# A change to a kernel

A Trainium2 kernel in Tile for eight cores. Each change is traced through the code before it is run; then its result is given, and at the end why.

## The inputs

From the reference program:

~~~python
D_MODEL = 1024
BATCH = 1
SEQ = 1024
DEPTH = 1
GRID_W = 64
CTX_LEN = 256
EPS = 1e-6
GLA_HEADS = 4
GLA_DK = D_MODEL // (2 * GLA_HEADS)
GLA_DV = D_MODEL // GLA_HEADS
GLA_WIDTH = GLA_HEADS * GLA_DV
GLA_RANK = 16
GLA_TAU = 16.0
GLA_CHUNK = 64
DIFF_DK = 64
DIFF_DV = 2 * DIFF_DK
DIFF_HEADS = D_MODEL // DIFF_DV
DIFF_WIDTH = DIFF_HEADS * DIFF_DV
Q_BLOCK = 128
ROPE_BASE = 10000.0
ROPE_AXIS_DIM = DIFF_DK // 2
IN_SIZES = (GLA_HEADS * GLA_DK, GLA_HEADS * GLA_DK, GLA_WIDTH, GLA_WIDTH, 2 * GLA_RANK,
            DIFF_HEADS * 2 * DIFF_DK, DIFF_HEADS * 2 * DIFF_DK, DIFF_WIDTH, DIFF_WIDTH,
            D_MODEL, D_MODEL)
IN_WIDTH = sum(IN_SIZES)
kernel_name = 'hybrid_gla_diffattn_gated_parallel_block'
_drawn_inputs = setup_float32
def setup_float32(seed: int = 0) -> dict:
    key = jax.random.key(0)
    ks = jax.random.split(key, 17)
    nrm = lambda k, shape, s: jax.random.normal(k, shape, jnp.float32) * s
    return {
        'x': nrm(ks[0], (BATCH, SEQ, D_MODEL), 1.0),
        'c': nrm(ks[1], (BATCH, D_MODEL), 1.0),
        'ctx': nrm(ks[2], (BATCH, CTX_LEN, D_MODEL), 1.0),
        'c_ctx': nrm(ks[3], (D_MODEL,), 1.0),
        'w_ada': nrm(ks[4], (DEPTH, D_MODEL, 3 * D_MODEL), D_MODEL ** -0.5),
        'b_ada': nrm(ks[5], (DEPTH, 3 * D_MODEL), 0.02),
        'w_in': nrm(ks[6], (DEPTH, D_MODEL, IN_WIDTH), D_MODEL ** -0.5),
        'gla_w_decay': nrm(ks[7], (DEPTH, 2, GLA_RANK, GLA_HEADS * GLA_DK), GLA_RANK ** -0.5),
        'gla_b_decay': nrm(ks[8], (DEPTH, 2, GLA_HEADS * GLA_DK), 0.1),
        'gla_norm': 1.0 + nrm(ks[9], (DEPTH, GLA_DV), 0.02),
        'diff_q_norm': 1.0 + nrm(ks[10], (DEPTH, DIFF_DK), 0.02),
        'diff_k_norm': 1.0 + nrm(ks[11], (DEPTH, DIFF_DK), 0.02),
        'diff_lambda': nrm(ks[12], (DEPTH, 4, DIFF_DK), 0.1),
        'diff_norm': 1.0 + nrm(ks[13], (DEPTH, DIFF_DV), 0.02),
        'w_br_gla': nrm(ks[14], (DEPTH, GLA_WIDTH, D_MODEL), GLA_WIDTH ** -0.5),
        'w_br_diff': nrm(ks[15], (DEPTH, DIFF_WIDTH, D_MODEL), DIFF_WIDTH ** -0.5),
        'w_out': nrm(ks[16], (DEPTH, D_MODEL, D_MODEL), D_MODEL ** -0.5),
    }
def setup_float32(seed=0):
    import zlib
    import numpy as np
    out = dict(_drawn_inputs(seed))
    spreads = {}
    factors = {'ctx': 2.682,
     'gla_b_decay': 4.365,
     'gla_norm': 8.0,
     'diff_q_norm': 8.0,
     'diff_k_norm': 8.0,
     'diff_lambda': 8.0,
     'diff_norm': 8.0}
    for name, (base, spread) in spreads.items():
        noise = np.random.default_rng([zlib.crc32(name.encode()), seed]).standard_normal(out[name].shape)
        drawn = base * np.exp(spread * noise) if base else spread * noise
        out[name] = __import__('jax').numpy.asarray(drawn.astype(out[name].dtype))
    for name, factor in factors.items():
        out[name] = (out[name] * factor).astype(out[name].dtype)
    return out
def setup_inputs():
    return {k: jnp.asarray(v).astype(jnp.bfloat16) for k, v in setup_float32(0).items()}
~~~

## The kernel

This version passes the check below.

~~~python
import contextlib
import math
import numpy as np
import ml_dtypes
import concourse.bass as bass
import concourse.tile as tile
from concourse import mybir
BF = mybir.dt.bfloat16
F32 = mybir.dt.float32
F32R = mybir.dt.float32r
F16 = mybir.dt.float16
AF = mybir.ActivationFunctionType
ALU = mybir.AluOpType
AX = mybir.AxisListType
ALL = ("core_a", "core_b", "hbm")
GROUPS = [list(range(8))]
EPS = 1e-6
LAM_INIT = 0.8 - 0.6 * math.exp(0.0)
def input_shard_spec():
    return {
        "w_ada": (None, None, ALL),
        "b_ada": (None, ALL),
        "gla_w_decay": (None, None, None, ("core_a", "core_b")),
        "gla_b_decay": (None, None, ("core_a", "core_b")),
        "gla_norm": (None, "hbm"),
        "ctx": (None, ALL, None),
    }
def _constants():
    p = np.arange(128)
    ident = np.eye(128, dtype=np.float32)
    d = p % 64
    inv = 10000.0 ** (-np.arange(0, 32, 2, dtype=np.float64) / 32)
    t = np.arange(1024)
    ang = np.where((d < 32)[:, None], (t // 64)[None, :], (t % 64)[None, :]) * inv[d % 16][:, None]
    cos, sin = np.cos(ang), np.sin(ang)
    rot = np.zeros((128, 128), np.float32)
    for o in range(128):
        if o % 32 < 16:
            rot[o + 16, o] = -1.0
        else:
            rot[o - 16, o] = 1.0
    blk = ((p[:, None] // 64) == (p[None, :] // 64)) / 64.0
    j = p[:, None]
    i = p[None, :]
    trif = np.concatenate([(j <= i) * 1.0 - (j <= 63), (j <= 63) * 1.0, np.ones((128, 1))], 1) / 16
    trib = np.concatenate([(j >= i) * 1.0 - (j >= 64), (j >= 64) * 1.0, np.ones((128, 1))], 1) / 16
    mf = (j <= i) * 1.0
    mb = (j >= i) * 1.0
    ones = np.ones((128, 128))
    cb = np.concatenate([ident, rot, blk, trif, trib, ones, mf, mb], 1).astype(ml_dtypes.bfloat16)
    cf = np.concatenate([cos, sin], 1).astype(np.float32)
    return cb, cf
def kernel(tc, ins, outs):
    nc = tc.nc
    out = outs[0]
    cb_np, cf_np = _constants()
    cb_d = nc.inline_tensor(cb_np, name="cb_tab")
    cf_d = nc.inline_tensor(cf_np, name="cf_tab")
    NB = cb_np.shape[1]
    pid = nc.sync.partition_id()
    w_in = ins["w_in"]
    col = lambda n: ins[n][:, :].flatten().rearrange("(p o) -> p o", o=1)
    es = contextlib.ExitStack()
    with es:
        P = es.enter_context(tc.sbuf_pool(name="persist", bufs=1))
        W2 = es.enter_context(tc.sbuf_pool(name="work2", bufs=2))
        PS = es.enter_context(tc.psum_pool(name="ps", bufs=1))
        nc.scalar.preload_act_table_set("natural_log_exp_and_others")
        def bank(dt=F32, shape=(128, 512)):
            return PS.tile(list(shape), dt, tag="mm", bufs=3, name="mm")
        SP = PS.tile([128, 2560], F32, name="SP")
        cb = P.tile([128, NB], BF, name="cb")
        cc = P.tile([16, 128], BF, name="cc")
        wada = P.tile([128, 8, 384], BF, name="wada", tag="tagD")
        bada = P.tile([128, 3], BF, name="bada")
        xown = P.tile([128, 1024], BF, name="xown", tag="xo")
        xctx = W2.tile([128, 1024], BF, name="xctx", tag="t2k", bufs=5)[0:32, :]
        nc.scalar.dma_start(out=cc[0:8, :], in_=ins["c"][:, :].flatten().rearrange("(k p) -> k p", p=128))
        nc.sync.dma_start(out=xown[:], in_=ins["x"][0, bass.ds(pid * 128, 128), :])
        nc.scalar.dma_start(out=cb[:, 0:128], in_=cb_d[:, 0:128])
        nc.sync.dma_start(out=xctx[:], in_=ins["ctx"][0, :, :])
        nc.scalar.dma_start(out=cc[8:16, :], in_=ins["c_ctx"][:].rearrange("(k p) -> k p", p=128))
        for hh in range(2):
            nc.sync.dma_start(out=wada[:, hh * 4:hh * 4 + 4, :], in_=ins["w_ada"][0, hh * 512:(hh + 1) * 512, :].rearrange("(k p) c -> p k c", p=128))
        nc.scalar.dma_start(out=bada[:], in_=ins["b_ada"][:, :].flatten().rearrange("(k p) -> p k", p=128))
        ident = cb[:, 0:128]
        blkm = cb[:, 256:384]
        trif = cb[:, 384:514]
        trib = cb[:, 514:644]
        ones = cb[:, 644:772]
        mskf = cb[:, 772:900]
        mskb = cb[:, 900:1028]
        cf = P.tile([128, 2048], F32, name="cf", tag="tagC")
        cosT, sinT = cf[:, 0:1024], cf[:, 1024:2048]
        bulk = []
        def bload(o, i):
            bulk.append(nc.sync.dma_start(out=o, in_=i))
        def wload(name, off, dyn=None, w=128):
            t = P.tile([128, 8, w], BF, name=name, tag=name)
            sl = slice(off, off + w) if dyn is None else bass.ds(dyn * 128 + off, w)
            bload(t[:], w_in[0, :, sl].rearrange("(k p) c -> p k c", p=128))
            return t
        gv_raw = P.tile([128, 4], BF, name="gv_raw")
        nc_ms = [P.tile([128, 512], F32R, name="kz"), P.tile([33, 1280], BF, name="lrT")]
        nc.vector.memset(nc_ms[0][:].bitcast(F32), 0.0)
        nc.vector.memset(nc_ms[1][32:33, :], 1.0)
        wdec = P.tile([33, 256], BF, name="wdec")
        lam_raw = P.tile([128, 256], BF, name="lam_raw")
        nc.vector.memset(wdec[:], 0.0)
        aload = lambda o, i: nc.gpsimd.dma_start(out=o, in_=i)
        sload = []
        for r in range(2):
            aload(gv_raw[r * 64:(r + 1) * 64, 0:1], col("diff_q_norm"))
            aload(gv_raw[r * 64:(r + 1) * 64, 1:2], col("diff_k_norm"))
        aload(gv_raw[:, 2:3], col("gla_norm"))
        aload(gv_raw[:, 3:4], col("diff_norm"))
        aload(lam_raw[:], ins["diff_lambda"][:, :, :].flatten().rearrange("(o c) -> o c", o=1).to_broadcast([128, 256]))
        aload(wdec[0:16, 0:128], ins["gla_w_decay"][0, 0, :, :])
        aload(wdec[16:32, 128:256], ins["gla_w_decay"][0, 1, :, :])
        aload(wdec[32:33, :], ins["gla_b_decay"][0, :, :].flatten().rearrange("(o c) -> o c", o=1))
        nc.sync.dma_start(out=cb[:, 128:NB], in_=cb_d[:, 128:NB])
        w_dq = wload("w_dq", 3104, pid)
        w_dk = wload("w_dk", 4128, pid)
        nfree = len(bulk)
        bload(cf[:], cf_d[:, :])
        w_lr = wload("w_lr", 3072, None, 32)
        wv = P.tile([128, 8, 256], BF, name="wv", tag="tagM")
        bload(wv[:, :, 128:256], w_in[0, :, bass.ds(pid * 128 + 5152, 128)].rearrange("(k p) c -> p k c", p=128))
        bload(wv[:, :, 0:128], w_in[0, :, bass.ds(pid * 128 + 1024, 128)].rearrange("(k p) c -> p k c", p=128))
        w_gk = wload("w_gk", 512, pid // 2)
        w_gq = wload("w_gq", 0, pid // 2)
        nwo = len(bulk) - 1
        w_gg = wload("w_gg", 2048, pid)
        w_dg = wload("w_dg", 6176, pid)
        w_mg = wload("w_mg", 7200, pid)
        w_md = wload("w_md", 8224, pid)
        wbg = P.tile([128, 8, 1024], BF, name="wbg", tag="wbg")
        bload(wbg[:], ins["w_br_gla"][0, :, :].rearrange("(k p) c -> p k c", p=128))
        epsc = P.tile([128, 3], F32, name="epsc")
        nc.vector.memset(epsc[:, 2:3], math.exp(-20.0))
        nc.vector.memset(epsc[:, 0:1], EPS)
        nc.vector.memset(epsc[:, 1:2], math.log(0.125))
        xs = [P.tile([128, 4, 160], F16, name=f"xs{hh}", tag=f"xs{hh}") for hh in range(2)]
        hraw = [P.tile([128, 8, 4, 160], F16, name=f"hraw{hh}", tag=f"tagA{hh}") for hh in range(2)]
        ssx = P.tile([128, 2], F32, name="ssx")
        nc.vector.memset(ssx[:], 1.0)
        sqa = W2.tile([128, 1024], BF, tag="t2k", name="sqa", bufs=5)
        sqb = W2.tile([128, 1024], BF, tag="t2k", name="sqb", bufs=5)
        nc.scalar.activation(out=sqa[:], in_=xown[:], func=AF.Square, accum_out=ssx[:, 0:1])
        nc.vector.tensor_tensor_reduce(out=sqb[0:32, :], in0=xctx[:], in1=xctx[:], scale=1.0, scalar=0.0, op0=ALU.mult, op1=ALU.add, accum_out=ssx[0:32, 1:2])
        nc.scalar.activation(out=ssx[:], in_=ssx[:], func=AF.Ln, scale=1.0 / 1024, bias=epsc[:, 0:1])
        nc.scalar.activation(out=ssx[:], in_=ssx[:], func=AF.Exp, scale=-0.5)
        dgx = P.tile([128, 128], F16, name="dgx")
        dgc = P.tile([32, 32], F16, name="dgc")
        nc.vector.tensor_scalar(out=dgx[:], in0=ident, scalar1=ssx[:, 0:1], scalar2=None, op0=ALU.mult)
        nc.vector.tensor_scalar(out=dgc[:], in0=ident[0:32, 0:32], scalar1=ssx[0:32, 1:2], scalar2=None, op0=ALU.mult)
        for hh in range(2):
            px = SP[:, hh * 1024:(hh + 1) * 1024]
            for kk in range(4):
                k = hh * 4 + kk
                o = kk * 128
                nc.tensor.matmul(px[:, o:o + 128], xown[:, k * 128:(k + 1) * 128], dgx[:], start=True, stop=True)
            for kk in range(4):
                k = hh * 4 + kk
                nc.tensor.matmul(px[:, 512 + kk * 32:512 + kk * 32 + 32], xctx[:, k * 128:(k + 1) * 128], dgc[:], start=True, stop=True)
            xcopy = nc.vector.tensor_copy(out=xs[hh][:, :, 0:128], in_=px[:, 0:512].rearrange("p (a b) -> p a b", b=128))
            nc.scalar.copy(out=xs[hh][:, :, 128:160], in_=px[:, 512:640].rearrange("p (a b) -> p a b", b=32))
        ccT_ps = bank(BF, (128, 16))
        nc.tensor.transpose(ccT_ps[:], cc[:], ident[0:16, 0:16])
        ccf = P.tile([128, 16], F32, name="ccf")
        nc.vector.tensor_copy(out=ccf[:], in_=ccT_ps[:])
        cce = P.tile([128, 16], F32, name="cce")
        nc.scalar.activation(out=cce[:], in_=ccf[:], func=AF.Exp, scale=-1.0)
        nc.vector.tensor_scalar(out=cce[:], in0=cce[:], scalar1=1.0, scalar2=None, op0=ALU.add)
        nc.vector.reciprocal(out=cce[:], in_=cce[:])
        sc = P.tile([128, 2, 8], BF, name="sc")
        nc.vector.tensor_tensor(out=sc[:].rearrange("p a b -> p (a b)"), in0=ccf[:], in1=cce[:], op=ALU.mult)
        mod_ps = bank(F32, (128, 3, 2))
        for jj in range(3):
            for k in range(8):
                nc.tensor.matmul(mod_ps[:, jj, :], wada[:, k, jj * 128:(jj + 1) * 128], sc[:, :, k], start=(k == 0), stop=(k == 7))
        badaf = P.tile([128, 3], F32, name="badaf")
        nc.vector.tensor_copy(out=badaf[:], in_=bada[:])
        mine = P.tile([128, 3, 2], F32, name="mine")
        mod = P.tile([128, 8, 6], F32, name="mod")
        for a in range(2):
            nc.vector.tensor_tensor(out=mine[:, :, a], in0=mod_ps[:, :, a], in1=badaf[:], op=ALU.add)
        with tc.collective(replica_groups=GROUPS, shared_outs=[hraw[0][:], mod[:], hraw[1][:]], sems=3) as c:
            gsem = lambda hh, rv: c.remote_dma_broadcast_einops(hraw[hh][:].rearrange("p r k c -> p r (k c)"), xs[hh][:].rearrange("p k c -> p (k c)"), remote_sem=rv, repeat="R p f -> S p R f")
            i0 = gsem(0, c.sems[0])
            gath = [c.last_trigger]
            i1 = c.remote_dma_broadcast_einops(mod[:], mine[:].rearrange("p a b -> p (a b)"), remote_sem=c.sems[1], repeat="R p f -> S p R f")
            i2 = gsem(1, c.sems[2])
            gath.append(c.last_trigger)
            c.wait_inc(c.sems[0], i0, acquire=[hraw[0][:]])
            c.wait_inc(c.sems[1], i1, acquire=[mod[:]])
            c.wait_inc(c.sems[2], i2, acquire=[hraw[1][:]])
        for b_ in bulk[nfree:]:
            tc.add_manual_dep(b_.ins, gath[-1].ins.name, mybir.DependencyInfo(mybir.DependencyClass.Sync, mybir.DependencyReason.DATA), reason="bulk after gather")
        for _ in range(13):
            wu = bank()
            nc.tensor.matmul(wu[:], ident, xown[:, 0:512], start=True, stop=True)
        modv = mod[:].rearrange("p r (j a) -> p (r j) a", a=2)
        sc1 = P.tile([128, 8, 2], F32, name="sc1")
        nc.vector.tensor_scalar(out=sc1[:], in0=modv[:, 8:16, :], scalar1=1.0, scalar2=None, op0=ALU.add)
        shf = P.tile([128, 8, 2], F32, name="shf")
        nc.vector.tensor_copy(out=shf[:], in_=modv[:, 0:8, :])
        hm = [P.tile([128, 8, 4, 128], F16, name=f"hm{hh}", tag=f"tagB{hh}") for hh in range(2)]
        hc = P.tile([128, 8, 256], F16, name="hc")
        for k in range(8):
            hr, ho = hraw[k // 4], hm[k // 4]
            kk = k % 4
            nc.vector.tensor_scalar(out=ho[:, :, kk, 0:128], in0=hr[:, :, kk, 0:128], scalar1=sc1[:, k, 0:1], scalar2=shf[:, k, 0:1], op0=ALU.mult, op1=ALU.add)
            nc.scalar.activation(out=hc[:, k, :].rearrange("p (a b) -> p a b", b=32), in_=hr[:, :, kk, 128:160], func=AF.Identity, scale=sc1[:, k, 1:2], bias=shf[:, k, 1:2])
        def hmov(k, c0, n):
            t = hm[k // 4]
            if c0 >= 1024:
                return hc[:, k, :]
            return t[:, c0 // 128:(c0 + n) // 128, k % 4, :]
        def hstat(k, i):
            t = hm[k // 4]
            if i >= 8:
                return hc[:, k, (i - 8) * 128:(i - 7) * 128]
            return t[:, i, k % 4, :]
        wo = []
        for hh in range(2):
            t = P.tile([128, 4, 1024], BF, name=f"wo{hh}", tag=f"tagA{hh}")
            wl = nc.sync.dma_start(out=t[:], in_=ins["w_out"][0, hh * 512:(hh + 1) * 512, :].rearrange("(k p) c -> p k c", p=128))
            tc.add_manual_dep(wl.ins, bulk[nwo].ins.name, mybir.DependencyInfo(mybir.DependencyClass.Sync, mybir.DependencyReason.DATA), reason="w_out last")
            wo += [t[:, kk, :] for kk in range(4)]
        gains = P.tile([128, 4], F32, name="gains")
        late = nc.vector.tensor_copy(out=gains[:], in_=gv_raw[:])
        tc.add_manual_dep(late.ins, xcopy.ins.name, mybir.DependencyInfo(mybir.DependencyClass.NoSync, mybir.DependencyReason.DATA), reason="after the gather's operands")
        nc.vector.tensor_scalar(out=gains[:, 2:3], in0=gains[:, 2:3], scalar1=0.5, scalar2=None, op0=ALU.mult)
        nc.vector.tensor_scalar(out=gains[:, 3:4], in0=gains[:, 3:4], scalar1=0.5 * (1.0 - LAM_INIT), scalar2=None, op0=ALU.mult)
        rotr = P.tile([128, 128], F32R, name="rotr")
        nc.vector.tensor_copy(out=rotr[:], in_=cb[:, 128:256])
        lprod = P.tile([128, 2, 64], F32, name="lprod")
        lv = lam_raw[:].rearrange("p (a b d) -> p a b d", a=2, b=2)
        late = nc.vector.tensor_tensor(out=lprod[:], in0=lv[:, :, 0, :], in1=lv[:, :, 1, :], op=ALU.mult)
        tc.add_manual_dep(late.ins, xcopy.ins.name, mybir.DependencyInfo(mybir.DependencyClass.NoSync, mybir.DependencyReason.DATA), reason="after the gather's operands")
        lsum = P.tile([128, 2], F32, name="lsum")
        nc.vector.tensor_reduce(out=lsum[:], in_=lprod[:], axis=AX.X, op=ALU.add)
        lexp = P.tile([128, 2], F32, name="lexp")
        nc.scalar.activation(out=lexp[:], in_=lsum[:], func=AF.Exp)
        nlam = P.tile([128, 1], F32, name="nlam")
        nc.vector.tensor_tensor(out=nlam[:], in0=lexp[:, 1:2], in1=lexp[:, 0:1], op=ALU.subtract)
        nc.vector.tensor_scalar(out=nlam[:], in0=nlam[:], scalar1=-LAM_INIT, scalar2=None, op0=ALU.add)
        def projT(o, w, c0, n):
            for k in range(8):
                nc.tensor.matmul(o, w[:, k, :], hmov(k, c0, n), start=(k == 0), stop=(k == 7))
            return o
        qT = P.tile([128, 1024], F32R, name="qT")
        kT = P.tile([128, 1280], F32R, name="kT")
        rq = P.tile([128, 8, 2], F32, name="rq")
        def rope(ps, gcol, dst, rr, c0):
            if rr is None:
                qg = ps[c0][1]
            else:
                qg = W2.tile([128, 512], F32R, tag="t2k", name="qg", bufs=5)
                nc.vector.scalar_tensor_tensor(out=qg[:], in0=ps[:, c0:c0 + 512], scalar=gains[:, gcol:gcol + 1], in1=rr[:, c0:c0 + 512], op0=ALU.mult, op1=ALU.mult)
            rp = bank()
            nc.tensor.matmul(rp[:], rotr[:], qg[:], start=True, stop=True)
            t1 = W2.tile([128, 512], F32, tag="t2k", name="qt1", bufs=5)
            nc.gpsimd.tensor_tensor(out=t1[:], in0=qg[:].bitcast(F32), in1=cosT[:, c0:c0 + 512], op=ALU.mult)
            t2 = W2.tile([128, 512], F32, tag="t2k", name="qt2", bufs=5)
            nc.vector.tensor_tensor(out=t2[:], in0=rp[:], in1=sinT[:, c0:c0 + 512], op=ALU.mult)
            nc.vector.tensor_tensor(out=dst[:, c0:c0 + 512], in0=t1[:], in1=t2[:], op=ALU.add)
        kps = SP[:, 0:1280]
        qps = {}
        rrk = P.tile([128, 1280], F32, name="rrk", tag="tagF")
        KC = ((0, 512), (512, 512), (1024, 256))
        V = P.tile([128, 10, 256], BF, name="V")
        kz, lrT = nc_ms
        la = P.tile([128, 10, 256], BF, name="la", tag="tagF")
        gbox = []
        def g_bcast():
            g_bc = P.tile([128, 1024], BF, name="g_bc", tag="tagE")
            for hh in range(2):
                gp = bank()
                for k in range(hh * 4, hh * 4 + 4):
                    gb = W2.tile([128, 128], BF, tag="gbr", name="gbr")
                    nc.vector.tensor_copy(out=gb[:], in_=modv[:, 16 + k, 0:1].to_broadcast([128, 128]))
                    nc.tensor.matmul(gp[:, (k % 4) * 128:(k % 4 + 1) * 128], gb[:], ident, start=True, stop=True)
                nc.scalar.activation(out=g_bc[:, hh * 512:(hh + 1) * 512], in_=gp[:], func=AF.Identity, scale=0.5)
            gbox.append(g_bc)
        def fold_g():
            g_bc = gbox[0]
            for k in range(8):
                nc.gpsimd.tensor_tensor(out=wo[k], in0=wo[k], in1=g_bc[:], op=ALU.mult)
        ksq = {}
        def k_sq(c0, n):
            ksq[c0] = W2.tile([128, 512], BF, tag="qsq", name="qsq", bufs=3)[:, 0:n]
            nc.scalar.activation(out=ksq[c0], in_=kps[:, c0:c0 + n], func=AF.Square)
        def k_rms(c0, n):
            ms = bank()[:, 0:n]
            nc.tensor.matmul(ms, blkm, ksq[c0], start=True, stop=True)
            nc.scalar.activation(out=rrk[:, c0:c0 + n], in_=ms, func=AF.Ln, bias=epsc[:, 0:1])
            nc.scalar.activation(out=rrk[:, c0:c0 + n], in_=rrk[:, c0:c0 + n], func=AF.Exp, scale=-0.5)
        msq_box = []
        def q_proj(c0):
            ps = projT(bank()[:], w_dq, c0, 512)
            sq = W2.tile([128, 512], BF, tag="qsq", name="qsq", bufs=3)
            nc.scalar.activation(out=sq[:], in_=ps, func=AF.Square)
            qg = W2.tile([128, 512], F32R, tag="t2k", name="qg", bufs=5)
            nc.scalar.activation(out=qg[:], in_=ps, func=AF.Identity, scale=gains[:, 0:1])
            qps[c0] = (sq, qg)
        def q_rms():
            msq = bank(F32, (128, 8, 2))
            for c0 in (0, 512):
                for s in range(4):
                    nc.tensor.matmul(msq[:, c0 // 128 + s, :], qps[c0][0][:, s * 128:(s + 1) * 128], cb[:, 256:384:64], start=True, stop=True)
            nc.scalar.activation(out=rq[:], in_=msq[:], func=AF.Ln, bias=epsc[:, 0:1])
            nc.scalar.activation(out=rq[:], in_=rq[:], func=AF.Exp, scale=-0.5, bias=epsc[:, 1:2])
        def k_ctx():
            nc.vector.scalar_tensor_tensor(out=kT[:, 1024:1280], in0=kps[:, 1024:1280], scalar=gains[:, 1:2], in1=rrk[:, 1024:1280], op0=ALU.mult, op1=ALU.mult)
            nc.vector.tensor_copy(out=kz[0:64, 0:256], in_=kT[0:64, 1024:1280].bitcast(F32))
        def kz_b():
            nc.scalar.copy(out=kz[64:128, 256:512], in_=kT[64:128, 0:256].bitcast(F32))
        def lr_proj(c0, n):
            ps = projT(bank()[0:32, 0:n], w_lr, c0, n)
            nc.vector.tensor_copy(out=lrT[0:32, c0:c0 + n], in_=ps)
        def v_proj(i2):
            ps = bank()
            for s in range(2):
                i = i2 * 2 + s
                for k in range(8):
                    nc.tensor.matmul(ps[:, s * 256:(s + 1) * 256], hstat(k, i), wv[:, k, :], start=(k == 0), stop=(k == 7))
            (nc.vector.tensor_copy if i2 % 2 else nc.scalar.copy)(out=V[:, i2 * 2:i2 * 2 + 2, :].rearrange("p a b -> p (a b)"), in_=ps[:])
        def z_la(i2):
            z = bank()
            for s in range(2):
                i = i2 * 2 + s
                nc.tensor.matmul(z[:, s * 256:(s + 1) * 256], lrT[:, i * 128:(i + 1) * 128], wdec[:], start=True, stop=True)
            e = W2.tile([128, 512], F32, tag="t2k", name="lae", bufs=5)
            nc.vector.tensor_scalar(out=e[:], in0=z[:], scalar1=-20.0, scalar2=None, op0=ALU.max)
            nc.scalar.activation(out=e[:], in_=e[:], func=AF.Exp, scale=-1.0)
            nc.scalar.activation(out=e[:], in_=e[:], func=AF.Ln, scale=math.exp(-20.0), bias=epsc[:, 2:3])
            nc.vector.scalar_tensor_tensor(out=la[:, i2 * 2:i2 * 2 + 2, :].rearrange("p a b -> p (a b)"), in0=z[:], scalar=-20.0, in1=e[:], op0=ALU.min, op1=ALU.subtract)
        Ep = [P.tile([128, 10, 130], F32, name=f"Ep{dd}", tag=f"Ep{dd}") for dd in range(2)]
        En = [P.tile([128, 10, 128], BF, name=f"En{dd}", tag=f"En{dd}") for dd in range(2)]
        def decays(dd, lo, hi):
            ps = bank()
            for i in range(lo, hi):
                o = (i - lo) * 130
                nc.tensor.matmul(ps[:, o:o + 130], la[:, i, dd * 128:(dd + 1) * 128], (trif, trib)[dd], start=True, stop=True)
            v = ps[:, 0:(hi - lo) * 130].rearrange("p (a b) -> p a b", b=130)
            nc.scalar.activation(out=Ep[dd][:, lo:hi, :], in_=v, func=AF.Exp)
            nc.scalar.activation(out=En[dd][:, lo:hi, :], in_=v[:, :, 0:128], func=AF.Exp, scale=-1.0)
        qs = [P.tile([128, 8, 128], BF, name=f"qs{dd}") for dd in range(2)]
        ks = [P.tile([128, 10, 128], BF, name=f"ks{dd}", tag=f"ks{dd}") for dd in range(2)]
        kb = [P.tile([128, 10, 128], BF, name=f"kb{dd}", tag=f"kb{dd}") for dd in range(2)]
        kst = [P.tile([128, 10, 128], BF, name=f"kst{dd}", tag=("tagF", "tagE")[dd]) for dd in range(2)]
        Z = [P.tile([128, 8, 128], BF, name=f"Z{dd}") for dd in range(2)]
        St = [P.tile([128, 128], F32, name=f"St{dd}") for dd in range(2)]
        gT = [P.tile([128, 1024], BF, name=f"gT{n}") for n in range(2)]
        m_send = P.tile([128, 8, 256], BF, name="m_send", tag="Ep0")
        m_recv = P.tile([128, 8, 256], BF, name="m_recv", tag="tagC")
        a_send = P.tile([128, 8, 256], BF, name="a_send")
        a_recv = P.tile([128, 8, 256], BF, name="a_recv", tag="tagD")
        PH = ((0, 80), (80, 128))
        b_send = [P.tile([128, 8, 80], BF, name="b_send0", tag="En0"), P.tile([128, 8, 48], BF, name="b_send1", tag="xs0")]
        b_recv = [P.tile([128, 8, 80], BF, name="b_recv0", tag="En1"), P.tile([128, 8, 48], BF, name="b_recv1", tag="xs1")]
        own = lambda t: t.rearrange("p (u s) -> p s u", s=8)
        f2 = lambda t: t.rearrange("p a b -> p (a b)")
        f3 = lambda t: t.rearrange("p (a b) -> p a b", b=128)
        def a2a_am():
            with tc.collective(replica_groups=GROUPS, shared_outs=[a_recv[:], m_recv[:]], sems=2) as c:
                ia = c.remote_dma_broadcast_einops(a_recv[:], a_send[:], remote_sem=c.sems[0], rearrange="R p S c -> S p R c")
                im = c.remote_dma_broadcast_einops(m_recv[:], m_send[:], remote_sem=c.sems[1], rearrange="R p S c -> S p R c")
                c.wait_inc(c.sems[0], ia, acquire=[a_recv[:]])
                c.wait_inc(c.sems[1], im, acquire=[m_recv[:]])
        def a2a(dst, src):
            with tc.collective(replica_groups=GROUPS, shared_outs=[dst[:]], sems=1) as c:
                (rv,) = c.sems
                inc = c.remote_dma_broadcast_einops(dst[:], src[:], remote_sem=rv, rearrange="R p S c -> S p R c")
                c.wait_inc(rv, inc, acquire=[dst[:]])
        def gla_k(ch):
            for c0, n in (ch,):
                ps = projT(bank()[:, 0:n], w_gk, c0, n)
                i0, i1 = c0 // 128, (c0 + n) // 128
                for dd in range(2):
                    nc.vector.tensor_tensor(out=f2(ks[dd][:, i0:i1, :]), in0=ps, in1=f2(En[dd][:, i0:i1, :]), op=ALU.mult)
                    bcol = 127 if dd == 0 else 0
                    for i in range(i0, i1):
                        nc.vector.tensor_scalar(out=kb[dd][:, i, :], in0=ks[dd][:, i, :], scalar1=Ep[dd][:, i, bcol:bcol + 1], scalar2=None, op0=ALU.mult)
        def gla_q(c0):
            if True:
                ps = projT(bank()[:], w_gq, c0, 512)
                i0, i1 = c0 // 128, c0 // 128 + 4
                for dd in range(2):
                    nc.vector.scalar_tensor_tensor(out=qs[dd][:, i0:i1, :], in0=f3(ps), scalar=128 ** -0.5, in1=Ep[dd][:, i0:i1, 0:128], op0=ALU.mult, op1=ALU.mult)
        def gla_kt(lo, hi, dd):
            if True:
                if True:
                    pt = bank(BF)
                    for i in range(lo, hi):
                        nc.tensor.transpose(pt[:, (i - lo) * 128:(i - lo + 1) * 128], kb[dd][:, i, :], ident)
                    nc.scalar.copy(out=f2(kst[dd][:, lo:hi, :]), in_=pt[:, 0:(hi - lo) * 128])
        orders = [[8, 9, 0, 1, 2, 3, 4, 5, 6, 7], [9, 8, 7, 6, 5, 4, 3, 2, 1, 0]]
        def gla_state(steps):
            for step in steps:
                u = bank(F32, (128, 2, 128)) if step < 9 else None
                for dd in range(2):
                    i = orders[dd][step]
                    if step >= 2:
                        nc.gpsimd.tensor_scalar(out=Z[dd][:, i, :], in0=St[dd][:], scalar1=Ep[dd][:, i, 128:129], scalar2=None, op0=ALU.mult)
                    if step == 9:
                        continue
                    nc.tensor.matmul(u[:, dd, :], kst[dd][:, i, :], V[:, i, 0:128], start=True, stop=True)
                    if step == 0:
                        nc.vector.tensor_copy(out=St[dd][:], in_=u[:, dd, :])
                    else:
                        nc.vector.scalar_tensor_tensor(out=St[dd][:], in0=St[dd][:], scalar=Ep[dd][:, i, 129:130], in1=u[:, dd, :], op0=ALU.mult, op1=ALU.add)
        last_tanh = [None]
        def gate(w, n, c0):
            if True:
                ps = projT(bank()[:], w, c0, 512)
                sg = W2.tile([128, 512], BF, tag="sg", name="sg")
                last_tanh[0] = nc.scalar.activation(out=sg[:], in_=ps, func=AF.Tanh, scale=0.5)
                nc.vector.scalar_tensor_tensor(out=gT[n][:, c0:c0 + 512], in0=sg[:], scalar=1.0, in1=ps, op0=ALU.add, op1=ALU.mult)
        def mix(w, jj, c0):
            if True:
                ps = projT(bank()[:], w, c0, 512)
                last_tanh[0] = nc.scalar.activation(out=m_send[:, :, jj * 128 + c0 // 8:jj * 128 + c0 // 8 + 64], in_=own(ps), func=AF.Tanh, scale=0.5)
        sms = {}
        def gla_scores(g, dd):
            if True:
                sp = bank()
                for c4 in range(4):
                    i = g * 4 + c4
                    nc.tensor.matmul(sp[:, c4 * 128:(c4 + 1) * 128], ks[dd][:, i, :], qs[dd][:, i, :], start=True, stop=True)
                sm = W2.tile([128, 4, 128], BF, tag=f"sm{dd}", name="sm")
                msk = (mskf if dd == 0 else mskb).rearrange("p (o b) -> p o b", o=1).to_broadcast([128, 4, 128])
                nc.vector.tensor_tensor(out=sm[:], in0=f3(sp[:]), in1=msk, op=ALU.mult)
                sms[g, dd] = sm
        def gla_out(g):
            oT = bank()
            for c4 in range(4):
                i = g * 4 + c4
                o = oT[:, c4 * 128:(c4 + 1) * 128]
                nc.tensor.matmul(o, V[:, i, 0:128], sms[g, 0][:, c4, :], start=True, stop=False)
                nc.tensor.matmul(o, V[:, i, 0:128], sms[g, 1][:, c4, :], start=False, stop=False)
                nc.tensor.matmul(o, Z[0][:, i, :], qs[0][:, i, :], start=False, stop=False)
                nc.tensor.matmul(o, Z[1][:, i, :], qs[1][:, i, :], start=False, stop=True)
            sq = W2.tile([128, 512], BF, tag="qsq", name="gsq", bufs=3)
            nc.scalar.activation(out=sq[:], in_=oT[:], func=AF.Square)
            nc.vector.scalar_tensor_tensor(out=a_send[:, :, g * 64:(g + 1) * 64], in0=own(oT[:]), scalar=gains[:, 2:3], in1=own(gT[0][:, g * 512:(g + 1) * 512]), op0=ALU.mult, op1=ALU.mult)
            ssp = bank()
            nc.tensor.matmul(ssp[:], ones, sq[:], start=True, stop=True)
            nc.scalar.copy(out=a_send[:, :, 128 + g * 64:192 + g * 64], in_=own(ssp[:]))
        osb = P.tile([128, 8, 128], BF, name="osb")
        oss = P.tile([128, 8], F32, name="oss")
        mhalf = P.tile([128, 4], F32, name="mhalf")
        nc.vector.memset(mhalf[:], -0.5)
        st = {}
        def attnS(qt):
            Es, Ds = [], []
            st[qt] = (Es, Ds)
            SS = [SP[:, 0:1280], SP[:, 1280:2560]]
            tk = slice(qt * 128, (qt + 1) * 128)
            nc.tensor.matmul(SP[:, 1024:1536], qT[:, tk], kz[:], start=True, stop=True)
            for c0 in (0, 512):
                for m in range(2):
                    pr = slice(m * 64, (m + 1) * 64)
                    kc = c0 + m * 256
                    nc.tensor.matmul(SP[:, m * 1536 + c0:m * 1536 + c0 + 512], qT[pr, tk], kT[pr, kc:kc + 512], start=True, stop=True)
            nm = []
            for m in range(2):
                nmx = W2.tile([128, 1], F32, tag="nmx", name="nmx", bufs=4)
                nc.vector.tensor_reduce(out=nmx[:], in_=SS[m], axis=AX.X, op=ALU.max, negate=True)
                nc.vector.tensor_tensor(out=nmx[:], in0=nmx[:], in1=rq[:, qt, m:m + 1], op=ALU.mult)
                nm.append(nmx)
            dns = []
            for m in range(2):
                E = W2.tile([128, 1280], BF, tag=f"E{m}", name="E", bufs=2)
                dn = W2.tile([128, 1], F32, tag=f"dn{m}", name="dn", bufs=2)
                nc.scalar.activation(out=E[:], in_=SS[m], func=AF.Exp, scale=rq[:, qt, m:m + 1], bias=nm[m][:], accum_out=dn[:])
                Es.append(E)
                dns.append(dn)
            for m in range(2):
                nc.vector.reciprocal(out=dns[m][:], in_=dns[m][:])
                D = W2.tile([128, 128], BF, tag=f"D{m}", name="D", bufs=2)
                if m == 0:
                    nc.vector.tensor_scalar(out=D[:], in0=ident, scalar1=dns[m][:], scalar2=None, op0=ALU.mult)
                else:
                    nc.vector.tensor_scalar(out=D[:], in0=ident, scalar1=dns[m][:], scalar2=nlam[:], op0=ALU.mult, op1=ALU.mult)
                Ds.append(D)
        def attnC(qt):
            Es, Ds = st[qt]
            AT = W2.tile([128, 10, 128], BF, tag="AT", name="AT", bufs=2)
            for gi, (lo, hi) in enumerate(((0, 4), (4, 8), (8, 10))):
                tp = bank()
                for kt in range(lo, hi):
                    o = tp[:, (kt - lo) * 128:(kt - lo + 1) * 128]
                    nc.tensor.matmul(o, Es[0][:, kt * 128:(kt + 1) * 128], Ds[0][:], start=True, stop=False)
                    nc.tensor.matmul(o, Es[1][:, kt * 128:(kt + 1) * 128], Ds[1][:], start=False, stop=True)
                nc.scalar.copy(out=f2(AT[:, lo:hi, :]), in_=tp[:, 0:(hi - lo) * 128])
            st[qt] = AT
        def attnV(qt):
            AT = st[qt]
            op = bank()
            for kt in range(10):
                nc.tensor.matmul(op[:, 0:128], AT[:, kt, :], V[:, kt, 128:256], start=(kt == 0), stop=(kt == 9))
            osq = W2.tile([128, 128], BF, tag="osq", name="osq", bufs=1)
            nc.scalar.activation(out=osq[:], in_=op[:, 0:128], func=AF.Square, accum_out=oss[:, qt:qt + 1])
            nc.vector.tensor_copy(out=osb[:, qt, :], in_=op[:, 0:128])
        def attn_out(lo, hi):
            n = hi - lo
            ro = W2.tile([128, 4], F32, tag="ro", name="ro")
            nc.vector.tensor_scalar(out=ro[:, 0:n], in0=oss[:, lo:hi], scalar1=1.0 / 128, scalar2=EPS, op0=ALU.mult, op1=ALU.add)
            nc.gpsimd.tensor_tensor(out=ro[:, 0:n], in0=ro[:, 0:n], in1=mhalf[:, 0:n], op=ALU.pow)
            ot = bank()
            for s in range(n):
                nc.vector.tensor_scalar(out=osb[:, lo + s, :], in0=osb[:, lo + s, :], scalar1=ro[:, s:s + 1], scalar2=None, op0=ALU.mult)
                nc.tensor.matmul(ot[:, s * 128:(s + 1) * 128], osb[:, lo + s, :], ident, start=True, stop=True)
            ph = int(lo >= 5)
            u = lo * 16 - PH[ph][0]
            nc.vector.scalar_tensor_tensor(out=b_send[ph][:, :, u:u + n * 16], in0=own(ot[:, 0:n * 128]), scalar=gains[:, 3:4], in1=own(gT[1][:, lo * 128:hi * 128]), op0=ALU.mult, op1=ALU.mult)
        xres = P.tile([128, 1024], BF, name="xres", tag="xo")
        nc.sync.dma_start(out=xres[:], in_=ins["x"][0, :, :].rearrange("(u s) f -> u s f", s=8)[:, bass.ds(pid, 1), :])
        yT = P.tile([128, 8, 128], BF, name="yT", tag="ks0")
        def p_diff(ph):
            lo, hi = PH[ph]
            n = hi - lo
            per = 4 if ph == 0 else 8
            for h in range(8 // per):
                pd = bank()
                for c in range(per):
                    ct = h * per + c
                    for k in range(8):
                        nc.tensor.matmul(pd[:, c * n:(c + 1) * n], wbd[k][:, ct * 128:(ct + 1) * 128], b_recv[ph][:, k, :], start=(k == 0), stop=(k == 7))
                sl = slice(h * per, (h + 1) * per)
                nc.vector.scalar_tensor_tensor(out=ty1[:, sl, lo:hi], in0=m_recv[:, sl, 128 + lo:128 + hi], scalar=1.0, in1=pd[:, 0:per * n].rearrange("p (a b) -> p a b", b=n), op0=ALU.add, op1=ALU.mult)
                nc.vector.tensor_tensor(out=yT[:, sl, lo:hi], in0=ty0[:, sl, lo:hi], in1=ty1[:, sl, lo:hi], op=ALU.add)
        fins = [P.tile([80, 1024], BF, name="fin0", tag="ks1"), P.tile([48, 1024], BF, name="fin1", tag="kb1")]
        def final(ph, hhs):
            lo, hi = PH[ph]
            n = hi - lo
            for hh in hhs:
                fo = bank()
                cs = slice(hh * 512, (hh + 1) * 512)
                nc.tensor.matmul(fo[0:n, :], ident[:, lo:hi], xres[:, cs], start=True, stop=False)
                for ct in range(8):
                    nc.tensor.matmul(fo[0:n, :], yT[:, ct, lo:hi], wo[ct][:, cs], start=False, stop=(ct == 7))
                (nc.vector.tensor_copy if hh else nc.scalar.copy)(out=fins[ph][:, cs], in_=fo[0:n, :])
        ov = out[0, :, :].rearrange("(p s) f -> p s f", s=8)
        def store(ph, with_b=False):
            lo, hi = PH[ph]
            n = hi - lo
            if ph == 0:
                fa = [P.tile([80, 8, 512], BF, name=f"fa{hh}", tag=f"tagB{hh}") for hh in range(2)]
            else:
                fb = P.tile([48, 8, 1024], BF, name="fb", tag="wbg")
                fa = [fb[:, :, hh * 512:(hh + 1) * 512] for hh in range(2)]
            fa = [t[:] if ph == 0 else t for t in fa]
            with tc.collective(replica_groups=GROUPS, shared_outs=fa + ([b_recv[1][:]] if with_b else []), sems=3 if with_b else 2) as c:
                if with_b:
                    ib = c.remote_dma_broadcast_einops(b_recv[1][:], b_send[1][:], remote_sem=c.sems[2], rearrange="R p S c -> S p R c")
                incs = [c.remote_dma_broadcast_einops(fa[hh], fins[ph][:, hh * 512:(hh + 1) * 512], remote_sem=c.sems[hh], repeat="R p f -> S p R f") for hh in range(2)]
                if with_b:
                    c.wait_inc(c.sems[2], ib, acquire=[b_recv[1][:]])
                for hh in range(2):
                    c.wait_inc(c.sems[hh], incs[hh], acquire=[fa[hh]])
            for hh in range(2):
                (nc.sync if hh else nc.scalar).dma_start(out=ov[lo:hi, :, hh * 512:(hh + 1) * 512], in_=fa[hh])
        ty0 = P.tile([128, 8, 128], F32, name="ty0", tag="tagM")
        ty1 = P.tile([128, 8, 128], F32, name="ty1", tag="Ep1")
        abox = []
        def a_norm():
            ssum = P.tile([128, 4, 128], F32, name="ssum", tag="kb0")
            av = a_recv[:].rearrange("p (h two) c -> p h two c", two=2)
            nc.vector.tensor_tensor(out=ssum[:], in0=av[:, :, 0, 128:256], in1=av[:, :, 1, 128:256], op=ALU.add)
            pre = nc.scalar.preload_act_table_set("natural_log_exp_and_others")
            nosync = mybir.DependencyInfo(mybir.DependencyClass.NoSync, mybir.DependencyReason.DATA)
            tc.add_manual_dep(pre.ins, last_tanh[0].ins.name, nosync, reason="table after the last tanh")
            ln = nc.scalar.activation(out=ssum[:], in_=ssum[:], func=AF.Ln, scale=1.0 / 256, bias=epsc[:, 0:1])
            tc.add_manual_dep(ln.ins, pre.ins.name, nosync, reason="one table for Ln and Exp")
            nc.scalar.activation(out=ssum[:], in_=ssum[:], func=AF.Exp, scale=-0.5)
            aT = P.tile([128, 4, 2, 128], BF, name="aT", tag="kb1")
            for hf in range(2):
                nc.vector.tensor_tensor(out=aT[:, :, hf, :], in0=av[:, :, hf, 0:128], in1=ssum[:], op=ALU.mult)
            aTv = aT[:].rearrange("p a b c -> p (a b) c")
            abox.append(aTv)
        def p_gla(hh):
            pg = bank()
            for c4 in range(4):
                ct = hh * 4 + c4
                for k in range(8):
                    nc.tensor.matmul(pg[:, c4 * 128:(c4 + 1) * 128], wbg[:, k, ct * 128:(ct + 1) * 128], abox[0][:, k, :], start=(k == 0), stop=(k == 7))
            sl = slice(hh * 4, hh * 4 + 4)
            nc.vector.scalar_tensor_tensor(out=ty0[:, sl, :], in0=m_recv[:, sl, 0:128], scalar=1.0, in1=f3(pg[:]), op0=ALU.add, op1=ALU.mult)
        wbd = []
        def load_wbd():
            for k, tag in enumerate(("w_dk", "w_dq", "w_gk", "w_gq", "w_gg", "w_dg", "w_mg", "w_md")):
                t = P.tile([128, 1024], BF, name=f"wbd{k}", tag=tag)
                nc.sync.dma_start(out=t[:], in_=ins["w_br_diff"][0, k * 128:(k + 1) * 128, :])
                wbd.append(t)
        L = lambda f, *a: (lambda: f(*a))
        fill = [
            (0.4, L(decays, 0, 8, 10)), (0.4, L(decays, 1, 8, 10)),
            (1.1, L(gla_k, (1024, 256))), (0.5, L(decays, 0, 0, 3)), (0.5, L(decays, 1, 0, 3)), (0.5, L(decays, 0, 3, 6)), (0.5, L(decays, 1, 3, 6)), (2.2, L(gla_k, (0, 512))),
            (0.4, L(decays, 0, 6, 8)), (0.4, L(decays, 1, 6, 8)), (0.3, L(gla_kt, 8, 10, 0)), (0.3, L(gla_kt, 8, 10, 1)), (2.2, L(gla_k, (512, 512))),
            (0.2, L(gla_state, range(0, 1))), (0.5, L(gla_kt, 0, 4, 0)), (0.5, L(gla_kt, 0, 4, 1)), (0.5, L(gla_kt, 4, 8, 0)), (0.5, L(gla_kt, 4, 8, 1)),
            (0.2, L(gla_state, range(1, 2))), (2.2, L(gla_q, 0)), (0.4, L(gla_state, range(2, 4))), (2.2, L(gla_q, 512)), (0.4, L(gla_state, range(4, 6))),
            (0.6, L(gla_scores, 0, 0)), (0.6, L(gla_scores, 0, 1)), (2.2, L(gate, w_gg, 0, 0)), (0.4, L(gla_state, range(6, 8))),
            (0.6, L(gla_scores, 1, 0)), (0.6, L(gla_scores, 1, 1)), (2.2, L(gate, w_gg, 0, 512)), (0.4, L(gla_state, range(8, 10))),
            (2.2, L(mix, w_mg, 0, 0)), (1.8, L(gla_out, 0)), (2.2, L(mix, w_mg, 0, 512)), (1.8, L(gla_out, 1)), (0.0, L(a2a, a_recv, a_send)),
            (2.2, L(mix, w_md, 1, 0)), (2.2, L(mix, w_md, 1, 512)), (0.0, L(a2a, m_recv, m_send)),
            (2.2, L(gate, w_dg, 1, 0)), (2.2, L(gate, w_dg, 1, 512)), (0.0, load_wbd), (0.0, a_norm), (0.5, L(attn_out, 0, 3)),
        ]
        total = sum(c for c, _ in fill)
        done = [0.0]
        def filler(upto):
            while fill and done[0] < upto * total:
                c, f = fill.pop(0)
                done[0] += c
                f()
        k_proj = lambda ch: projT(kps[:, ch[0]:ch[0] + ch[1]], w_dk, *ch)
        q_proj(0)
        q_proj(512)
        k_proj(KC[0])
        rope(qps, 0, qT, None, 0)
        k_proj(KC[1])
        rope(qps, 0, qT, None, 512)
        k_proj(KC[2])
        q_rms()
        k_sq(*KC[0])
        k_sq(*KC[1])
        lr_proj(1024, 256)
        k_rms(*KC[0])
        k_rms(*KC[1])
        k_sq(*KC[2])
        lr_proj(0, 512)
        rope(kps, 1, kT, rrk, 0)
        k_rms(*KC[2])
        g_bcast()
        v_proj(4)
        rope(kps, 1, kT, rrk, 512)
        kz_b()
        k_ctx()
        z_la(4)
        lr_proj(512, 512)
        fold_g()
        v_proj(0)
        attnS(0)
        z_la(0)
        v_proj(1)
        z_la(1)
        v_proj(2)
        z_la(2)
        v_proj(3)
        z_la(3)
        for qt in range(8):
            if qt < 7:
                attnS(qt + 1)
            attnC(qt)
            if qt == 7:
                final(0, (0,))
            attnV(qt)
            filler((qt + 1) / 5.5)
            if qt == 5:
                attn_out(3, 5)
                a2a(b_recv[0], b_send[0])
                p_gla(0)
                p_gla(1)
            if qt == 6:
                p_diff(0)
        attn_out(5, 8)
        final(0, (1,))
        store(0, True)
        p_diff(1)
        final(1, (0, 1))
        store(1)
~~~

## The check

Each version is built for the chip and then run in the instruction-level simulator with its race detector on. The run must end, and the outputs must be finite and agree with the reference within bounds. A version can fail by a data race, a semaphore race, a deadlock, NaN or inf, wrong values, a read of memory that it has not written, or a refusal by the build. The simulator fills memory that was never written with NaN and refuses most reads of bytes that still belong to an earlier tile. Tile gives a tile its slot at its first write; tiles of one tag take their slots in the order in which the code first writes them, while other ready work may be reordered; a deadlock over slots is found when the kernel is built.

## Change 1, to the kernel above

~~~diff
--- before.py
+++ after.py
@@ -298,8 +298,11 @@
             nc.scalar.activation(out=rrk[:, c0:c0 + n], in_=ms, func=AF.Ln, bias=epsc[:, 0:1])
             nc.scalar.activation(out=rrk[:, c0:c0 + n], in_=rrk[:, c0:c0 + n], func=AF.Exp, scale=-0.5)
         msq_box = []
-        def q_proj(c0):
-            ps = projT(bank()[:], w_dq, c0, 512)
+        def kq_group(items, ks_):
+            for o, w, c0, n in items:
+                for k in ks_:
+                    nc.tensor.matmul(o, w[:, k, :], hmov(k, c0, n), start=(k == 0), stop=(k == 7))
+        def q_post(c0, ps):
             sq = W2.tile([128, 512], BF, tag="qsq", name="qsq", bufs=3)
             nc.scalar.activation(out=sq[:], in_=ps, func=AF.Square)
             qg = W2.tile([128, 512], F32R, tag="t2k", name="qg", bufs=5)
@@ -320,6 +323,13 @@
         def lr_proj(c0, n):
             ps = projT(bank()[0:32, 0:n], w_lr, c0, n)
             nc.vector.tensor_copy(out=lrT[0:32, c0:c0 + n], in_=ps)
+        def lr_proj_x():
+            ps = bank()
+            for k in range(8):
+                for g in range(4):
+                    nc.tensor.matmul(ps[g * 32:(g + 1) * 32, 0:256], w_lr[:, k, :], hmov(k, g * 256, 256), start=(k == 0), stop=(k == 7))
+            for g in range(4):
+                (nc.scalar.copy if g % 2 else nc.vector.tensor_copy)(out=lrT[0:32, g * 256:(g + 1) * 256], in_=ps[g * 32:(g + 1) * 32, 0:256])
         def v_proj(i2):
             ps = bank()
             for s in range(2):
@@ -509,7 +519,11 @@
             n = hi - lo
             ro = W2.tile([128, 4], F32, tag="ro", name="ro")
             nc.vector.tensor_scalar(out=ro[:, 0:n], in0=oss[:, lo:hi], scalar1=1.0 / 128, scalar2=EPS, op0=ALU.mult, op1=ALU.add)
-            nc.gpsimd.tensor_tensor(out=ro[:, 0:n], in0=ro[:, 0:n], in1=mhalf[:, 0:n], op=ALU.pow)
+            if hi == 8:
+                nc.scalar.activation(out=ro[:, 0:n], in_=ro[:, 0:n], func=AF.Ln)
+                nc.scalar.activation(out=ro[:, 0:n], in_=ro[:, 0:n], func=AF.Exp, scale=-0.5)
+            else:
+                nc.gpsimd.tensor_tensor(out=ro[:, 0:n], in0=ro[:, 0:n], in1=mhalf[:, 0:n], op=ALU.pow)
             ot = bank()
             for s in range(n):
                 nc.vector.tensor_scalar(out=osb[:, lo + s, :], in0=osb[:, lo + s, :], scalar1=ro[:, s:s + 1], scalar2=None, op0=ALU.mult)
@@ -517,13 +531,11 @@
             ph = int(lo >= 5)
             u = lo * 16 - PH[ph][0]
             nc.vector.scalar_tensor_tensor(out=b_send[ph][:, :, u:u + n * 16], in0=own(ot[:, 0:n * 128]), scalar=gains[:, 3:4], in1=own(gT[1][:, lo * 128:hi * 128]), op0=ALU.mult, op1=ALU.mult)
-        xres = P.tile([128, 1024], BF, name="xres", tag="xo")
-        nc.sync.dma_start(out=xres[:], in_=ins["x"][0, :, :].rearrange("(u s) f -> u s f", s=8)[:, bass.ds(pid, 1), :])
         yT = P.tile([128, 8, 128], BF, name="yT", tag="ks0")
         def p_diff(ph):
             lo, hi = PH[ph]
             n = hi - lo
-            per = 4 if ph == 0 else 8
+            per = 4
             for h in range(8 // per):
                 pd = bank()
                 for c in range(per):
@@ -533,17 +545,24 @@
                 sl = slice(h * per, (h + 1) * per)
                 nc.vector.scalar_tensor_tensor(out=ty1[:, sl, lo:hi], in0=m_recv[:, sl, 128 + lo:128 + hi], scalar=1.0, in1=pd[:, 0:per * n].rearrange("p (a b) -> p a b", b=n), op0=ALU.add, op1=ALU.mult)
                 nc.vector.tensor_tensor(out=yT[:, sl, lo:hi], in0=ty0[:, sl, lo:hi], in1=ty1[:, sl, lo:hi], op=ALU.add)
-        fins = [P.tile([80, 1024], BF, name="fin0", tag="ks1"), P.tile([48, 1024], BF, name="fin1", tag="kb1")]
-        def final(ph, hhs):
-            lo, hi = PH[ph]
-            n = hi - lo
-            for hh in hhs:
-                fo = bank()
-                cs = slice(hh * 512, (hh + 1) * 512)
-                nc.tensor.matmul(fo[0:n, :], ident[:, lo:hi], xres[:, cs], start=True, stop=False)
-                for ct in range(8):
-                    nc.tensor.matmul(fo[0:n, :], yT[:, ct, lo:hi], wo[ct][:, cs], start=False, stop=(ct == 7))
-                (nc.vector.tensor_copy if hh else nc.scalar.copy)(out=fins[ph][:, cs], in_=fo[0:n, :])
+        fins = [P.tile([80, 1024], BF, name="fin0", tag="ks1"), P.tile([128, 512], BF, name="fin1", tag="xo")]
+        xown_v = ins["x"][0, :, :].rearrange("(u s) f -> u s f", s=8)
+        def load_res():
+            nc.sync.dma_start(out=fins[0][:], in_=xown_v[0:80, bass.ds(pid, 1), :])
+            for hh in range(2):
+                nc.sync.dma_start(out=fins[1][hh * 64:(hh + 1) * 64, :], in_=xown_v[64:128, bass.ds(pid, 1), hh * 512:(hh + 1) * 512])
+        def final0(hh):
+            fo = bank()
+            cs = slice(hh * 512, (hh + 1) * 512)
+            for ct in range(8):
+                nc.tensor.matmul(fo[0:80, :], yT[:, ct, 0:80], wo[ct][:, cs], start=(ct == 0), stop=(ct == 7))
+            nc.vector.tensor_tensor(out=fins[0][:, cs], in0=fo[0:80, :], in1=fins[0][:, cs], op=ALU.add)
+        def final1():
+            fo = bank()
+            for ct in range(8):
+                for hh in range(2):
+                    nc.tensor.matmul(fo[hh * 64:(hh + 1) * 64, :], yT[:, ct, 64:128], wo[ct][:, hh * 512:(hh + 1) * 512], start=(ct == 0), stop=(ct == 7))
+            nc.vector.tensor_tensor(out=fins[1][:], in0=fo[:], in1=fins[1][:], op=ALU.add)
         ov = out[0, :, :].rearrange("(p s) f -> p s f", s=8)
         def store(ph, with_b=False):
             lo, hi = PH[ph]
@@ -557,7 +576,7 @@
             with tc.collective(replica_groups=GROUPS, shared_outs=fa + ([b_recv[1][:]] if with_b else []), sems=3 if with_b else 2) as c:
                 if with_b:
                     ib = c.remote_dma_broadcast_einops(b_recv[1][:], b_send[1][:], remote_sem=c.sems[2], rearrange="R p S c -> S p R c")
-                incs = [c.remote_dma_broadcast_einops(fa[hh], fins[ph][:, hh * 512:(hh + 1) * 512], remote_sem=c.sems[hh], repeat="R p f -> S p R f") for hh in range(2)]
+                incs = [c.remote_dma_broadcast_einops(fa[hh], (fins[0][:, hh * 512:(hh + 1) * 512] if ph == 0 else fins[1][hh * 64 + 16:hh * 64 + 64, :]), remote_sem=c.sems[hh], repeat="R p f -> S p R f") for hh in range(2)]
                 if with_b:
                     c.wait_inc(c.sems[2], ib, acquire=[b_recv[1][:]])
                 for hh in range(2):
@@ -607,7 +626,7 @@
             (0.6, L(gla_scores, 1, 0)), (0.6, L(gla_scores, 1, 1)), (2.2, L(gate, w_gg, 0, 512)), (0.4, L(gla_state, range(8, 10))),
             (2.2, L(mix, w_mg, 0, 0)), (1.8, L(gla_out, 0)), (2.2, L(mix, w_mg, 0, 512)), (1.8, L(gla_out, 1)), (0.0, L(a2a, a_recv, a_send)),
             (2.2, L(mix, w_md, 1, 0)), (2.2, L(mix, w_md, 1, 512)), (0.0, L(a2a, m_recv, m_send)),
-            (2.2, L(gate, w_dg, 1, 0)), (2.2, L(gate, w_dg, 1, 512)), (0.0, load_wbd), (0.0, a_norm), (0.5, L(attn_out, 0, 3)),
+            (2.2, L(gate, w_dg, 1, 0)), (2.2, L(gate, w_dg, 1, 512)), (0.0, load_wbd), (0.0, load_res), (0.0, a_norm), (0.5, L(attn_out, 0, 3)),
         ]
         total = sum(c for c, _ in fill)
         done = [0.0]
@@ -616,14 +635,19 @@
                 c, f = fill.pop(0)
                 done[0] += c
                 f()
-        k_proj = lambda ch: projT(kps[:, ch[0]:ch[0] + ch[1]], w_dk, *ch)
-        q_proj(0)
-        q_proj(512)
-        k_proj(KC[0])
+        qb = [bank(), bank()]
+        items = [(qb[0][:], w_dq, 0, 512), (qb[1][:], w_dq, 512, 512)] + [(kps[:, c0:c0 + n], w_dk, c0, n) for c0, n in KC]
+        lo4, hi4 = range(0, 4), range(4, 8)
+        kq_group(items, lo4)
+        kq_group(items[0:1], hi4)
+        q_post(0, qb[0][:])
+        kq_group(items[1:2], hi4)
+        q_post(512, qb[1][:])
+        kq_group(items[2:3], hi4)
         rope(qps, 0, qT, None, 0)
-        k_proj(KC[1])
+        kq_group(items[3:4], hi4)
         rope(qps, 0, qT, None, 512)
-        k_proj(KC[2])
+        kq_group(items[4:5], hi4)
         q_rms()
         k_sq(*KC[0])
         k_sq(*KC[1])
@@ -631,7 +655,7 @@
         k_rms(*KC[0])
         k_rms(*KC[1])
         k_sq(*KC[2])
-        lr_proj(0, 512)
+        lr_proj_x()
         rope(kps, 1, kT, rrk, 0)
         k_rms(*KC[2])
         g_bcast()
@@ -640,7 +664,6 @@
         kz_b()
         k_ctx()
         z_la(4)
-        lr_proj(512, 512)
         fold_g()
         v_proj(0)
         attnS(0)
@@ -656,7 +679,7 @@
                 attnS(qt + 1)
             attnC(qt)
             if qt == 7:
-                final(0, (0,))
+                final0(0)
             attnV(qt)
             filler((qt + 1) / 5.5)
             if qt == 5:
@@ -667,8 +690,8 @@
             if qt == 6:
                 p_diff(0)
         attn_out(5, 8)
-        final(0, (1,))
+        final0(1)
         store(0, True)
         p_diff(1)
-        final(1, (0, 1))
+        final1()
         store(1)
~~~

### Trace

1. Hunks in diff order.
- `q_proj` becomes `kq_group(items, ks_)` plus `q_post(c0, ps)`; touches "mm" banks, `kps`, and tags qsq and t2k.
- `lr_proj_x` is new: four 32-partition strips of one "mm" bank, copied into `lrT[0:32, 0:1024]`.
- `attn_out` with `hi == 8` uses Ln and Exp on ScalarE instead of the GpSimd pow.
- `xres` and its load go; `p_diff` always takes `per = 4`.
- `fins[1]` becomes [128, 512] on tag "xo" (it was on "kb1"). `load_res` fills both `fins` with the residual. `final0` and `final1` replace `final`.
- `store` sends `fins[1][hh*64+16 : hh*64+64, :]` in phase 1.
- `load_res` enters `fill` after `load_wbd`; the opening sequence and the calls are renamed or moved, and `lr_proj(512, 512)` goes.

2. Open groups in `kq_group`. `items` holds `qb[0]`, `qb[1]` and kps columns 0:512, 512:1024, 1024:1280. With `lo4`, all five groups receive k=0..3, with start at k=0 and no stop. Does a later start clear an earlier group's bits? `SP` is 2560 fp32 = 10240 B = five 2 KiB banks, so the kps pieces lie in its banks 0, 1 and 2, while qb[0] and qb[1] are two further tiles. The Trainium skill (PSUM) gives the zero region as one 2 KiB bank by the written quadrants. Five groups in five banks, so none touches another. The `hi4` calls carry k=4..7 with stop at 7, once per item: 0, 1, 2, 3, 4. Each sum has eight terms.

3. "mm" slots: three. First writes go qb[0], qb[1], then `rp` of the first rope in the third slot. The second `rp` needs qb[0]'s slot, last read by `q_post(0, ...)`, whose two ScalarE ops depend only on `kq_group(items[0:1], hi4)`, already issued. `msq` then needs qb[1]'s slot, freed by `q_post(512, ...)`. No wait points forward. In t2k, two `qg` are live, each rope adds t1 and t2: 4 of 5 at the first rope, and `qg` of c0=0 is released after it. The same sequence of tiles as before in that tag.

4. Data of the moved pieces. `rope(qps, 0, qT, None, 0)` reads `ps[c0][1]`; `q_post` still sits in the old body, ending in `qps[c0] = (sq, qg)`. `rope(..., 512)` comes after `q_post(512, ...)`. `k_sq(*KC[0])` follows all the k groups. Every name has its writer ahead.

5. `lr_proj_x`. For k=0, g=0: out `ps[0:32, 0:256]`, start; g=1: `ps[32:64, 0:256]`, start; g=3: `ps[96:128, 0:256]`, start. Four groups are open in one bank at once. Does the start of g=1 wipe g=0's partial sum? M is 32 (`w_lr` has w=32), so each start covers one quadrant; the skill's PSUM page states that groups in different quadrants of one bank are independent. At k=1, g=0 adds; at k=7 all stop. The row tile is the same (K=128), and output starts at 0/32/64/96 are the legal column tiles. Column tiles may write one bank on disjoint partitions.

6. Indices: `hmov(k, g*256, 256)` gives `t[:, 2g:2g+2, k%4, :]`, 256 columns; g=3 gives 6:8. Never c0 >= 1024, so `hc` is left to `lr_proj(1024, 256)`. Columns written in `lrT` are 0:256, 256:512, 512:768, 768:1024: exactly what the two old calls wrote. `z_la(0)` to `z_la(3)` read them later; `z_la(4)` reads 1024:1280.

7. The copies go from partitions 32g to partition 0: vector for g=0 and 2, scalar for g=1 and 3. Is a shift legal? Each operand has its own start partition, on a quadrant start, with 32 channels; the VectorE hold model even speaks of input and output quadrants separately. The two engines read different quadrants of one bank, which does not collide; Tile orders same-bank pairs of engines besides. fp32 PSUM to bf16 SBUF is an ordinary read.

8. `attn_out(5, 8)`: `ro[:, 0:3]` is oss/128 + EPS, positive; Ln then Exp with scale -0.5 gives the same power -0.5. Both run in place on ScalarE with Tile's dependencies. Both functions are in the set that `a_norm` preloads, and loads are placed by the toolchain anyway. `mhalf` remains used for (0,3) and (3,5).

9. `load_res`, who writes `fins` first? `fins[0]` takes tag ks1 after `ks[1]`, last read in `gla_scores(1, 1)`, which precedes `load_res` in `fill`. `fins[1]` takes "xo" (1024 B in a 2048 B slot) after `xown`, last read by the 13 `wu` matmuls. Both releases lie behind. On the sync queue the `wbd` loads are ahead; they wait on `w_*` readers, of which the last is the `gate(w_dg, 1, 512)` already issued. No cycle. "kb1" now carries only `kb[1]` and `aT`.

10. Does `load_res` run before `final0(0)`? At qt=5 `filler(6/5.5)` has an upto above 1, so every entry pops, the 0.0-cost ones included, since the list ends with cost 0.5. `final0(0)` is at qt=7, after `p_diff(0)` at qt=6. The order closes.

11. Residual mapping. Row u of `xown_v[:, pid]` is token 8u+pid, as `xres` had it. `fins[0]` takes u 0:80, all 1024 columns. `fins[1]` takes u 64:128 in two 64-partition halves, columns 0:512 and 512:1024. The source [64,1,512] against [64,512] has the unit middle dim that the old `xres` load also had; sizes agree. bf16 x survives exactly.

12. `final1`: ct=0 hh=0 writes `fo[0:64, :]` with start (quadrants 0 and 1), hh=1 writes `fo[64:128, :]` with start (quadrants 2 and 3). Middle trip ct=4 adds to both, ct=7 stops. Disjoint quadrants again, so sums stand. `yT[:, ct, 64:128]`: columns 64:80 come from `p_diff(0)`, 80:128 from `p_diff(1)`, which is called just before. All 128 by 512 of `fo` is written before the add. The add has one PSUM input, so it is legal on VectorE.

13. `store(1)`: `fins[1][16:64, :]` holds u 80:128 of columns 0:512, and `fins[1][80:128, :]` those of 512:1024; each is [48, 512] against `fa[hh]` [48, 8, 512]. Phase 0 sends [80, 512]. A source starting at partition 16 or 80 is a DMA source, not an engine operand; the helper's own asserts are not printed. Semaphore counts and acquires are untouched.

14. `p_diff(1)`: per=4, n=48, so 192 columns per bank and two trips; slices 0:4 and 4:8 cover all eight. For ph=0, 320 columns as before.

15. Weighing: nothing found that fails. The riskiest access is the interleaved accumulation in one bank, in `lr_proj_x` and `final1`; it is closed by the strips `ps[g * 32:(g + 1) * 32, ...]` and `fo[hh * 64:(hh + 1) * 64, :]` being whole quadrants. Residual doubt stays with the partition-shifting copies and the offset remote source. The forecast is a pass.

Verdict before the run: it passes the check (chance of passing: 80 in 100).

### Result

The version passed the check.

## Why change 1 passed

A near version deadlocked:

~~~text
concourse.bass_interp.DeadlockException: Deadlock detected!
Tile aT_1505 (needed by I-1506, InstTensorTensor from kernel.py::601) is waiting for a slot of tag 'kb1' of pool 'persist' (bufs=1); all of that tag's slots are held by fin1_361.
If the tiles on a line above must be live at the same time, raise bufs= for their tag or give some of them another tag.
Core 0, ins I-1533, InstMatmult from kernel.py::609 deadlocked waiting for instruction I-1506, InstTensorTensor from kernel.py::601 to complete in instruction I-1533
Core 0, ins I-1534, InstMatmult from kernel.py::609 deadlocked waiting for instruction I-1507, InstTensorTensor from kernel.py::601 to complete in instruction I-1534
[cut]
~~~

From that version to this one:

~~~diff
--- before.py
+++ after.py
@@ -546,5 +546,5 @@
                 nc.vector.scalar_tensor_tensor(out=ty1[:, sl, lo:hi], in0=m_recv[:, sl, 128 + lo:128 + hi], scalar=1.0, in1=pd[:, 0:per * n].rearrange("p (a b) -> p a b", b=n), op0=ALU.add, op1=ALU.mult)
                 nc.vector.tensor_tensor(out=yT[:, sl, lo:hi], in0=ty0[:, sl, lo:hi], in1=ty1[:, sl, lo:hi], op=ALU.add)
-        fins = [P.tile([80, 1024], BF, name="fin0", tag="ks1"), P.tile([128, 512], BF, name="fin1", tag="kb1")]
+        fins = [P.tile([80, 1024], BF, name="fin0", tag="ks1"), P.tile([128, 512], BF, name="fin1", tag="xo")]
         xown_v = ins["x"][0, :, :].rearrange("(u s) f -> u s f", s=8)
         def load_res():
~~~

The place that broke in the near version was the slot of `fins[1]`. The change makes the residual load in `load_res` its first write, and `fill` places `(0.0, load_res)` before `(0.0, a_norm)`. So `fin1` takes its slot before `aT` exists and keeps it until `store(1)`.

The near version gave it `tag="kb1"`, which `aT = P.tile([128, 4, 2, 128], BF, name="aT", tag="kb1")` also needs, with `bufs=1`. Its message says that `aT_1505` waits for a slot of 'kb1' held by `fin1_361`. `fin1` cannot be released first: `final1` needs `yT`, which needs `ty0`, which `p_gla` computes from `aT`. The blocked I-1533 and I-1534 are likely those `p_gla` matmuls.

The rule is the one given under "The check": a tile takes its slot at its first write, and tiles of one tag are first written in the order in which the code writes them. The version here says `tag="xo"`, whose only other tile is `xown`, last read by the `wu` matmuls long before.

In the kernel before the change `fin1` sat on kb1 safely, because `final` first wrote it after `p_gla` had read `aT`.

The trace in hindsight. The forecast was right. Step 9 decided it: "xo" comes after `xown`'s last read, and kb1 is left to `kb[1]` and `aT`. It did not spell out the `aT` cycle that the move avoids, and step 15 ranked the shared-bank accumulation as riskiest instead.

Step 3's "depend only on" is too narrow: the Identity activation in `q_post` also reads `gains`, whose writer is ahead in the code, so its conclusion stands. Step 10's clause "since the list ends with cost 0.5" is not needed, though its conclusion is true. Every entry pops because 6/5.5 is above 1, so `done[0]` never reaches `upto * total`, whatever the last cost.

The other counts hold on recount: five `SP` banks, 320 and 192 columns, u 80:128 from partition 16 or 80.

The pass settles, for build and simulator, the partition-shifting copies of step 7 and the offset remote source of step 13, whose asserts are not printed. On a chip: not run.

To carry over. When a change makes a load the new first write of a tile whose tag has `bufs=1`, list every tile of its tag that is first written later, and check that the early tile's last read does not depend on one of them.
